# A change to a kernel

A Trainium2 kernel in Tile. Each change is traced through the code before it is run; then its result is given, and at the end why.

## The inputs

From the reference program:

~~~python
D_MODEL = 1024
BATCH = 1
SEQ = 512
DEPTH = 1
CHUNK = 64
Q_BLOCK = 128
NORM_EPS = 1e-6
MASK_VALUE = -1e30
TINY = 1e-30
MIX_WIDTH = D_MODEL
HGRN_HEADS = 4
HGRN_WIDTH = MIX_WIDTH // 4
HGRN_KEY_DIM = HGRN_WIDTH // HGRN_HEADS
HGRN_VAL_DIM = HGRN_WIDTH // HGRN_HEADS
POOL_WINDOWS = (2, 4, 8, 16)
POOL_GROUPS = len(POOL_WINDOWS)
POOL_WIDTH = MIX_WIDTH // 4
POOL_GROUP_DIM = POOL_WIDTH // POOL_GROUPS
FOX_HEADS = 8
FOX_WIDTH = MIX_WIDTH // 2
FOX_HEAD_DIM = FOX_WIDTH // FOX_HEADS
IN_WIDTHS = (HGRN_WIDTH, HGRN_WIDTH, HGRN_WIDTH, HGRN_WIDTH,
             POOL_WIDTH, POOL_WIDTH,
             FOX_WIDTH, FOX_WIDTH, FOX_WIDTH, FOX_WIDTH, FOX_HEADS)
IN_WIDTH = int(sum(IN_WIDTHS))
IN_SPLIT_POINTS = tuple(int(v) for v in np.cumsum(IN_WIDTHS)[:-1])
RWKV_HEAD = 64
RWKV_HEADS = D_MODEL // RWKV_HEAD
RWKV_DIM = RWKV_HEADS * RWKV_HEAD
DECAY_LORA = 64
ICLR_LORA = 64
GATE_LORA = 160
GN_EPS = 64e-5
RWKV_COLS = sum(RWKV_SPLIT)
NSA_HEAD = 64
CONV_W = 3
def setup_inputs(seed=0):
    out = dict(first_inputs(seed))
    for name, value in second_inputs(seed + 1).items():
        if name != "x":
            out[name + "_2"] = value
    return out
def setup_inputs(seed=0):
    import zlib
    import numpy as np
    out = dict(_drawn_inputs(seed))
    spreads = {}
    factors = {'rwkv_a0_2': 2.791, 'rwkv_ln_b_2': 4.801, 'cmp_pos_k_2': 8.0, 'ffn_conv_b_2': 4.124}
    for name, (base, spread) in spreads.items():
        noise = np.random.default_rng([zlib.crc32(name.encode()), seed]).standard_normal(out[name].shape)
        drawn = base * np.exp(spread * noise) if base else spread * noise
        out[name] = __import__('jax').numpy.asarray(drawn.astype(out[name].dtype))
    for name, factor in factors.items():
        out[name] = (out[name] * factor).astype(out[name].dtype)
    return out
~~~

## The kernel

This version passes the check below. Parts that the changes do not touch are left out, as marked.

~~~python
from contextlib import ExitStack
import concourse.bass as bass
import concourse.tile as tile
from concourse import mybir
F32 = mybir.dt.float32
F32R = mybir.dt.float32r
I32 = mybir.dt.int32
U8 = mybir.dt.uint8
AF = mybir.ActivationFunctionType
ALU = mybir.AluOpType
AX = mybir.AxisListType
PSUM = bass.MemoryType.PSUM
T = 512
D = 1024
NT = T // 128
KD = D // 128
EPS = 1e-6
BIG = 1e30
WB = 2
class Prog:
    def __init__(self, tc, ctx, args, out, dbg=None):
        self.tc, self.nc, self.a, self.out = tc, tc.nc, args, out
        self.dbg = dbg or {}
        self.const = ctx.enter_context(tc.tile_pool(name="const", bufs=1))
        self.sb = ctx.enter_context(tc.tile_pool(name="sb", bufs=1))
        self.dram = ctx.enter_context(tc.tile_pool(name="dram", bufs=1, space=bass.MemoryType.DRAM))
        self.ph = None
        self.ps = ctx.enter_context(tc.tile_pool(name="ps", bufs=1, space=PSUM))
    def F(self, name, dt=F32, tag="F"):
        return self.ph.tile([128, T], dt, tag=tag, name=name, bufs=self.bufs[tag])
    def S(self, name, shape, dt=F32, bufs=4):
        return self.sb.tile(list(shape), dt, tag="S_" + name, name=name, bufs=bufs)
    def C(self, shape, dt, name):
        return self.ph.tile(list(shape), dt, tag="C_" + name, name=name, bufs=1)
    def P(self, tag, name, bufs=2, shape=(128, 512)):
        return self.ps.tile(list(shape), F32, tag=tag, name=name, bufs=bufs)
    def affine(self, out, src, pattern, op, fill, base, cm):
        self.nc.gpsimd.affine_select(out=out, in_=src, pattern=pattern, compare_op=op, fill=fill, base=base, channel_multiplier=cm)
    def consts(self):
        nc, const = self.nc, self.const
        z = const.tile([128, 128], F32, name="zer")
        nc.gpsimd.memset(z, 0.0)
        o = const.tile([128, 128], F32, name="onesq")
        nc.gpsimd.memset(o, 1.0)
        self.zero, self.one = z, o
        self.ident = const.tile([128, 128], F32, name="ident")
        self.affine(self.ident, z, [[1, 128]], ALU.not_equal, 1.0, 0, -1)
        blk = const.tile([128, 128], F32, name="blk")
        nc.gpsimd.memset(blk, 0.0)
        nc.gpsimd.memset(blk[0:64, 0:64], 1.0)
        nc.gpsimd.memset(blk[64:128, 64:128], 1.0)
        self.blkr = const.tile([128, 128], F32R, name="blkr")
        nc.vector.tensor_copy(self.blkr, blk)
        self.eps = const.tile([128, 1], F32, name="eps")
        nc.vector.memset(self.eps, EPS)
        self.one1 = o[:, 0:1]
    def columns(self, items, name):
        nc = self.nc
        n = sum(r for _, _, r in items)
        st = self.F("vs" + name)[:, 0:128]
        if any(r * 128 != ap.shape[0] for _, ap, r in items):
            nc.gpsimd.memset(st, 0.0)
        r0 = 0
        offs = {}
        for key, ap, r in items:
            full = ap.shape[0] // 128
            nc.sync.dma_start(out=st[r0:r0 + full, :], in_=ap[0:full * 128].rearrange("(k p) -> k p", p=128))
            rem = ap.shape[0] - full * 128
            if rem:
                nc.sync.dma_start(out=st[r0 + full:r0 + full + 1, 64:64 + rem], in_=ap[full * 128:].unsqueeze(0))
            offs[key] = (r0, r)
            r0 += r
        pt = self.P("pb", "pv" + name)
        nc.tensor.transpose(pt[:, 0:n], st[0:n, :], self.ident[0:n, 0:n])
        t = self.C([128, n], F32, "vt" + name)
        nc.vector.tensor_copy(t, pt[:, 0:n])
        for key, (r, c) in offs.items():
            self.col[key] = t[:, r:r + c]
    def split(self, raw, shape):
        wh = self.sb.tile(list(shape), F32R, tag="wh", name="wh", bufs=WB)
        wl = self.sb.tile(list(shape), F32R, tag="wl", name="wl", bufs=WB)
        self.nc.scalar.activation(wh, raw, AF.Copy)
        self.nc.vector.tensor_tensor(wl, raw, wh.bitcast(F32), op=ALU.subtract)
        return wh, wl
    def wF(self, w, c0, n=128, r0=0, kt=KD):
        raw = self.sb.tile([128, kt, 128], F32, tag="wr", name="wr", bufs=WB)
        if n < 128:
            self.nc.gpsimd.memset(raw, 0.0)
        self.nc.sync.dma_start(out=raw[:, :, 0:n], in_=w[r0:r0 + kt * 128, c0:c0 + n].rearrange("(k p) n -> p k n", p=128))
        return self.split(raw, [128, kt, 128])
    def wT(self, w, r0, c0s, kt=4, n=256):
        raw = self.sb.tile([128, kt, n], F32, tag="wr", name="wrt", bufs=WB)
        o = 0
        for c0, m in c0s:
            self.nc.sync.dma_start(out=raw[:, :, o:o + m], in_=w[r0:r0 + kt * 128, c0:c0 + m].rearrange("(k p) n -> p k n", p=128))
            o += m
        return self.split(raw, [128, kt, n])
    def mm3(self, out, lh, ll, rh, rl, first, last):
        mm = self.nc.tensor.matmul
        mm(out, lhsT=lh, rhs=rh, start=first, stop=False)
        mm(out, lhsT=lh, rhs=rl, start=False, stop=False)
        mm(out, lhsT=ll, rhs=rh, start=False, stop=last)
    def projF(self, w, X, c0, n=128):
        wh, wl = self.wF(w, c0, n)
        p = self.P("pj", "pj")
        for k in range(KD):
            self.mm3(p, wh[:, k], wl[:, k], X[0][k], X[1][k], k == 0, k == KD - 1)
        return p
    def projT(self, w, X, c0s):
        p = [self.P("pj", "pt") for _ in range(2)]
        for kh in range(2):
            wh, wl = self.wT(w, kh * 512, c0s)
            for t in range(NT):
                o = p[t // 2].rearrange("p (a b) -> p a b", b=256)[:, t % 2]
                for k in range(4):
                    kk = kh * 4 + k
                    ts = slice(t * 128, t * 128 + 128)
                    self.mm3(o, X[0][kk][:, ts], X[1][kk][:, ts], wh[:, k], wl[:, k], kk == 0 and t % 2 == 0, kk == KD - 1 and t % 2 == 1)
        return [q.rearrange("p (a b) -> p a b", b=256) for q in p]
    def rstd(self, ss, n, name):
        g = self.nc.gpsimd
        s = self.S("rs0", [128, 1])
        g.tensor_tensor(s, ss[:, 0:1], ss[:, 1:2], op=ALU.add)
        r = self.S("rstd", [128, 1])
        g.tensor_scalar(r, s, 1.0 / n, EPS, op0=ALU.mult, op1=ALU.add)
        r2 = self.S("rstd2", [128, 1])
        g.tensor_tensor(r2, r, self.mhalf, op=ALU.pow)
        return r2
    def bcast(self, g, name):
        t = self.sb.tile([128, D], F32, tag="gb", name=name, bufs=2)
        self.nc.sync.dma_start(out=t, in_=g.to_broadcast([128, D]))
        return t
    def load_x(self, src, t):
        x = [self.F("x") for _ in range(2)]
        for h in range(2):
            self.nc.sync.dma_start(out=x[h], in_=src[t * 128:(t + 1) * 128, h * 512:(h + 1) * 512])
        return x
    def norm_begin(self, g):
        gb = self.bcast(g, "gpre")
        hh = self.sb.tile([128, KD, T], F32R, tag="hh", name="hh", bufs=1)
        hl = self.sb.tile([128, KD, T], F32R, tag="hl", name="hl", bufs=1)
        return gb, hh, hl
    def norm_block(self, N, t, x, tag="pb"):
        nc = self.nc
        gb, hh, hl = N
        ss = self.S("ss", [128, 2])
        for c in range(2):
            sq = self.F("sq")
            nc.scalar.activation(sq, x[c], AF.Square, accum_out=ss[:, c:c + 1])
        r = self.rstd(ss, D, "pre")
        for q in range(2):
            xn = self.F("xn")
            nc.vector.scalar_tensor_tensor(xn, x[q], r, gb[:, q * 512:(q + 1) * 512], op0=ALU.mult, op1=ALU.mult)
            p = self.P(tag, "ptr").rearrange("p (a b) -> p a b", b=128)
            for k in range(4):
# ... lines 156 to 161 left out
    def norm_end(N):
        return [N[1][:, k] for k in range(KD)], [N[2][:, k] for k in range(KD)]
    def hl(self, src, name, eng_l=None, tag="F"):
        h = self.F(name + "h", F32R, tag)
        l = self.F(name + "l", F32R, tag)
        self.nc.scalar.activation(h, src, AF.Copy)
        (eng_l or self.nc.vector).tensor_tensor(l, src, h.bitcast(F32), op=ALU.subtract)
        return h, l
    def blocksum(self, sq, ps):
        h, l = self.hl(sq, "bs", self.nc.gpsimd)
        self.nc.tensor.matmul(ps, lhsT=self.blkr, rhs=h, start=True, stop=False)
        self.nc.tensor.matmul(ps, lhsT=self.blkr, rhs=l, start=False, stop=True)
    def outproj(self, w, kt, X, src, g, dst, N=None):
        nc = self.nc
        gb = self.bcast(g, "gpost")
        tags = ["pj", "pa", "pb", "pc"]
        y = [[self.P(tags[t], f"y{h}") for h in range(2)] for t in range(NT)]
        last = WB
        def step(k, t, wh, wl):
            xh, xl = X(k)
            ts = slice(t * 128, (t + 1) * 128)
            for h in range(2):
                hs = slice(h * 512, (h + 1) * 512)
                self.mm3(y[t][h], xh[:, ts], xl[:, ts], wh[:, hs], wl[:, hs], k == 0, k == kt - 1)
        keep = []
        for k in range(kt):
            raw = self.sb.tile([128, D], F32, tag="wr", name="wo", bufs=WB)
            nc.sync.dma_start(out=raw, in_=w[k * 128:(k + 1) * 128, :])
            wh, wl = self.split(raw, [128, D])
            if k < kt - last:
                for t in range(NT):
                    step(k, t, wh, wl)
            else:
                keep.append((k, wh, wl))
        for t in range(NT):
            x = self.load_x(src, t)
            for k, wh, wl in keep:
                step(k, t, wh, wl)
            ss = self.S("ss", [128, 2])
            for h in range(2):
                jk = self.F("jk")
                nc.scalar.activation(jk, y[t][h], AF.Square, accum_out=ss[:, h:h + 1])
            r = self.rstd(ss, D, "post")
            for h in range(2):
                yn = self.F("yn")
                nc.vector.scalar_tensor_tensor(yn, y[t][h], r, gb[:, h * 512:(h + 1) * 512], op0=ALU.mult, op1=ALU.mult)
                nc.vector.tensor_tensor(x[h], x[h], yn, op=ALU.add)
                nc.sync.dma_start(out=dst[t * 128:(t + 1) * 128, h * 512:(h + 1) * 512], in_=x[h])
            if N is not None:
                self.norm_block(N, t, x, tags[t])
    def silu_gate(self, p, name):
        s = self.F("sg" + name)
        self.nc.scalar.activation(s, p, AF.Sigmoid)
        self.nc.vector.tensor_tensor(s, p, s, op=ALU.mult)
        return s
    def hgrn_masks(self):
# ... lines 218 to 228 left out
        for l in range(8):
            m = self.C([128, 128], U8, f"hm{l}")
            lo, hi = (0.0, 1.0) if l == 0 else (float(1 << (l - 1)), float(1 << l))
            a = self.F("mxa")[:, 0:128]
            nc.vector.tensor_scalar(a, xf, lo, None, op0=ALU.is_ge)
            nc.vector.scalar_tensor_tensor(m, xf, hi, a, op0=ALU.is_lt, op1=ALU.mult)
            self.hm.append(m)
    def log_sigmoid(self, out, z, n, tmp):
        nc = self.nc
        nc.scalar.activation(tmp, z, AF.Abs)
        nc.scalar.activation(tmp, tmp, AF.Exp, scale=-1.0)
        nc.scalar.activation(tmp, tmp, AF.Ln, bias=self.one1[0:n])
        nc.vector.scalar_tensor_tensor(out, z, 0.0, tmp, op0=ALU.min, op1=ALU.subtract)
    def hgrn_pair(self, p, q, k, zf, V):
# ... lines 243 to 252 left out
        for l in range(8):
# ... lines 254 to 261 left out
            else:
                L = 1 << (l - 1)
                nb = T // (2 * L)
                v = lambda x: x.rearrange("p (n l) -> p n l", l=2 * L)
                d = self.F("hgd")
                nc.vector.tensor_tensor(v(d), v(b), v(b)[:, :, L - 1:L].to_broadcast([128, nb, 2 * L]), op=ALU.subtract)
                e = self.F("hge")
                nc.scalar.activation(v(e)[:, :, 0:L], v(d)[:, :, 0:L], AF.Exp, scale=-1.0)
# ... lines 270 to 274 left out
            for h in range(2):
                ps = self.P("pa", "hgs")
                r = slice(64 * h, 64 * h + 64)
                for c in range(NT):
                    cs = slice(c * 128, c * 128 + 128)
                    nc.tensor.matmul(ps[:, cs], lhsT=kx[r, cs], rhs=qx[r, cs], start=True, stop=True)
                w = lambda x: x.rearrange("p (c t) -> p c t", t=128)
                nc.vector.copy_predicated(w(acc[h]), self.hm[l].unsqueeze(1).to_broadcast([128, NT, 128]), w(ps))
# ... lines 283 to 295 left out
        for c in range(NT - 1):
            nc.tensor.transpose(pk[:, c], kb[:, c * 128:c * 128 + 128], self.ident)
        kt = self.F("hgkT").rearrange("p (c t) -> p c t", t=128)
        nc.vector.tensor_copy(kt[:, 0:NT - 1], pk[:, 0:NT - 1])
        o = self.P("pc", "hgo")
        St = None
        for c in range(NT):
            cs = slice(c * 128, c * 128 + 128)
            for h in range(2):
                r = slice(64 * h, 64 * h + 64)
                vh = V[c // 2][:, c % 2, (2 * p + h) * 64:(2 * p + h) * 64 + 64]
                nc.tensor.matmul(o[r, cs], lhsT=vh, rhs=acc[h][:, cs], start=True, stop=(c == 0))
                if c:
                    nc.tensor.matmul(o[r, cs], lhsT=St[r, :], rhs=qb[r, cs], start=False, stop=True)
# ... lines 310 to 322 left out
        sq = self.F("hgsq")
# ... lines 324 to 394 left out
    def fox_consts(self):
        nc = self.nc
        self.mb = self.C([128, 512], F32, "mb")
        nc.gpsimd.memset(self.mb, 0.0)
        self.affine(self.mb, self.mb, [[-1, 512]], ALU.is_ge, BIG, 384, 1)
        s = self.ph.tile([128, 1024], F32, tag="V", name="selt", bufs=2)
        s = s[0:16].rearrange("p (h m) -> p h m", m=128)
        nc.gpsimd.memset(s, 0.0)
        self.affine(s, s, [[1, 8], [0, 128]], ALU.not_equal, 1.0, 0, -1)
        self.affine(s, s, [[1, 8], [0, 128]], ALU.not_equal, 1.0, 8, -1)
        self.sel = self.C([16, 8, 128], F32R, "sel")
        nc.vector.tensor_copy(self.sel, s)
# ... lines 407 to 416 left out
        lo = self.F("flo", F32R)[0:8]
# ... lines 418 to 420 left out
    def fox_head(self, h, Q, K, V, o, odd):
        nc = self.nc
        PTh = self.ph.tile([128, 1664], F32R, tag="PT", name="PTh", bufs=4)
        PTl = self.ph.tile([128, 1664], F32R, tag="PT", name="PTl", bufs=4)
# ... lines 425 to 450 left out
    def fold(self, out, p, odd, cols=None):
        nc = self.nc
        t = self.F("fold")
        lo, hi = slice(0, 64), slice(64, 128)
        a, b = (hi, lo) if odd else (lo, hi)
        nc.scalar.activation(t[a], p[b], AF.Copy)
        nc.vector.tensor_tensor(out[a], p[a], t[a], op=ALU.add)
    def block1(self):
        nc, a = self.nc, self.a
        w = a["w_in"][0]
        N = self.norm_begin(a["pre_norm_g"])
        for t in range(NT):
            self.norm_block(N, t, self.load_x(a["x"][0], t))
        X = self.norm_end(N)
# ... lines 465 to 485 left out
        V = [self.ph.tile([128, 2, 8, 2, 64], F32R, tag="V", name="V", bufs=2) for _ in range(2)]
# ... lines 487 to 498 left out
        for j in range(4):
            pq = self.projF(w, X, 1536 + 128 * j)
            Q = self.stacks(pq, "Q", False, -0.125)
            pk = self.projF(w, X, 2048 + 128 * j)
            K = self.stacks(pk, "K", True)
# ... lines 504 to 515 left out
        M = [], []
        for j, c0 in enumerate([768, 896, 1280, 1408, 3072, 3200, 3328, 3456]):
            g = self.silu_gate(self.projF(w, X, c0), "g")
            nc.vector.tensor_tensor(g, g, mixed[j], op=ALU.mult)
            h, l = self.hl(g, "mx", nc.gpsimd)
            M[0].append(h)
            M[1].append(l)
        N = self.norm_begin(a["norm_mix_pre_2"])
        self.outproj(a["w_out"][0], KD, lambda k: (M[0][k], M[1][k]), a["x"][0], a["post_norm_g"], self.x1, N)
        return self.norm_end(N)
    def rwkv_consts(self):
# ... lines 527 to 550 left out
        self.scr = [[self.dram.tile([2 * 33280], F32, name=f"scr{i}{g}") for i in range(2)] for g in range(2)]
        self.scn = [self.dram.tile([2 * 33280], F32, name=f"scn{g}") for g in range(2)]
# ... lines 553 to 556 left out
        self.oad = self.dram.tile([D, T], F32, name="oad")
    @staticmethod
    def plane(d, e):
        return d.rearrange("(e c q) -> e c q", e=2, c=8)[e, :, 0:4096].rearrange("c (p u) -> p c u", u=64)
    @staticmethod
    def diag(d):
        return d.rearrange("(b r) -> b r", r=1040)[:, 0:1024].rearrange("b (j u) -> b j u", u=64)[:, :, 0:16]
    def mix(self, p, m, tag="F"):
        t = self.F("mixd", tag=tag)
        self.nc.scalar.activation(t, p, AF.Identity, scale=self.omu[:, m:m + 1])
        self.nc.vector.scalar_tensor_tensor(t[:, 1:], p[:, :T - 1], self.col["mu"][:, m:m + 1], t[:, 1:], op0=ALU.mult, op1=ALU.add)
        return t
    def rwkv_lora(self, w, X):
        nc = self.nc
        m = self.mix(self.projF(w, X, 3072), 24)
        nc.scalar.activation(m[0:64], m[0:64], AF.Tanh)
        self.wx = self.F("wx", F32R, "lo")
        self.ax = self.F("ax", F32R, "lo")
        lo, hi = slice(0, 64), slice(64, 128)
        nc.scalar.activation(self.wx[lo], m[lo], AF.Copy)
        nc.scalar.activation(self.ax[hi], m[hi], AF.Copy)
        nc.vector.tensor_tensor(self.wx[hi], m[lo], self.wx[lo].bitcast(F32), op=ALU.subtract)
        nc.vector.tensor_tensor(self.ax[lo], m[hi], self.ax[hi].bitcast(F32), op=ALU.subtract)
        m = self.mix(self.projF(w, X, 3200), 25)
        nc.scalar.activation(m, m, AF.Sigmoid)
        self.gx = self.hl(m, "gx", tag="lo")
        raw = self.sb.tile([128, KD, 128], F32, tag="wr", name="wm", bufs=WB)
        nc.gpsimd.memset(raw, 0.0)
        nc.sync.dma_start(out=raw[:, :, 0:48], in_=w[:, 5920:5968].rearrange("(k p) n -> p k n", p=128))
        nc.sync.dma_start(out=raw[:, :, 64:96], in_=w[:, 3328:3360].rearrange("(k p) n -> p k n", p=128))
        wh, wl = self.split(raw, [128, KD, 128])
        p = self.P("pj", "pj")
        for k in range(KD):
            self.mm3(p, wh[:, k], wl[:, k], X[0][k], X[1][k], k == 0, k == KD - 1)
        m = self.mix(p, 26)
        nc.scalar.activation(m[64:96], m[64:96], AF.Sigmoid)
        self.gt = self.F("gt", F32R, "lo")
        q = [slice(32 * i, 32 * i + 32) for i in range(4)]
        nc.scalar.activation(self.gt[q[0]], m[q[2]], AF.Copy)
        nc.scalar.activation(self.gt[q[2]], m[q[2]], AF.Copy)
        nc.vector.tensor_tensor(self.gt[q[1]], m[q[2]], self.gt[q[2]].bitcast(F32), op=ALU.subtract)
        sg = self.F("sgl")
        nc.scalar.activation(sg[0:48], p[0:48], AF.Sigmoid)
        pt = self.P("pb", "glt")
        for t in range(NT):
            nc.tensor.transpose(pt[:, t * 48:t * 48 + 48], sg[0:48, t * 128:(t + 1) * 128], self.ident[0:48, 0:48])
        self.gates = self.sb.tile([128, NT, 48], F32, tag="gates", name="gates", bufs=1)
        nc.vector.tensor_copy(self.gates, pt[:, 0:NT * 48].rearrange("p (t c) -> p t c", c=48))
    def lora_weights(self, j):
        nc, a = self.nc, self.a
        cs = slice(j * 128, j * 128 + 128)
        w2, a2, g2 = a["rwkv_w2_2"][0], a["rwkv_a2_2"][0], a["rwkv_g2_2"][0]
        raw = self.F("lraw").rearrange("p (i n) -> p i n", i=4)
        for i, src in ((0, w2), (1, a2)):
            for e in range(2):
                nc.sync.dma_start(out=raw[64 * e:64 * e + 64, i], in_=src[:, cs])
        nc.sync.dma_start(out=raw[:, 2], in_=g2[0:128, cs])
        for i in range(3):
            nc.sync.dma_start(out=raw[32 * i:32 * i + 32, 3], in_=g2[128:160, cs])
        h = self.F("lh", F32R, "lp").rearrange("p (i n) -> p i n", i=4)
        l = self.F("ll", F32R, "lp").rearrange("p (i n) -> p i n", i=4)
        nc.scalar.activation(h[:, 0:3], raw[:, 0:3], AF.Copy)
        nc.scalar.activation(h[0:96, 3], raw[0:96, 3], AF.Copy)
        nc.gpsimd.tensor_tensor(l[:, 0:3], raw[:, 0:3], h[:, 0:3].bitcast(F32), op=ALU.subtract)
        nc.gpsimd.tensor_tensor(h[64:96, 3], raw[64:96, 3], h[64:96, 3].bitcast(F32), op=ALU.subtract)
        return h, l
    def rwkv_prep(self, j, r, k, v, L):
        nc, col = self.nc, self.col
        mm = nc.tensor.matmul
        c1 = lambda key: col[key][:, j:j + 1]
        lo, hi = slice(0, 64), slice(64, 128)
        Lh, Ll = L
        p = self.P("pa", "lw")
        mm(p, lhsT=Lh[:, 0], rhs=self.wx, start=True, stop=False)
        mm(p, lhsT=Ll[lo, 0], rhs=self.wx[lo], start=False, stop=True)
        sg = self.F("rsg")
        nc.scalar.activation(sg, p, AF.Sigmoid, bias=c1("w0"))
        p = self.P("pa", "la")
        mm(p, lhsT=Lh[:, 1], rhs=self.ax, start=True, stop=False)
        mm(p, lhsT=Ll[hi, 1], rhs=self.ax[hi], start=False, stop=True)
# ... lines 637 to 644 left out
        nc.scalar.activation(gv, cum, AF.Exp, scale=E5)
        sq = self.F("rsq")
        nc.scalar.activation(sq, k, AF.Square, scale=c1("k_k"))
        p = self.P("pa", "rn")
        self.blocksum(sq, p)
        n2 = self.F("rn2")
        nc.vector.tensor_scalar(n2, p, 1e-24, None, op0=ALU.max)
# ... lines 652 to 664 left out
        self.blocksum(rk, p)
        bon = self.F("rbon", tag="bon")
        nc.vector.tensor_tensor(bon, p, v, op=ALU.mult)
        c4 = lambda x, hf: x[:, hf * 256:(hf + 1) * 256].rearrange("p (c t) -> p c t", t=64)
        st = [[self.F("rst", tag="st").rearrange("p (c x t) -> p c x t", c=4, x=2) for _ in range(2)] for _ in range(2)]
        bk = [self.F("rbk").rearrange("p (c x t) -> p c x t", c=4, x=2) for _ in range(2)]
        for hf in range(2):
            s = st[0][hf]
            nc.vector.scalar_tensor_tensor(s[:, :, 0, 1:64], c4(kk, hf)[:, :, 1:64], -1.0, c4(gi, hf)[:, :, 0:63], op0=ALU.mult, op1=ALU.mult)
            nc.vector.tensor_scalar(s[:, :, 0, 0:1], c4(kk, hf)[:, :, 0:1], -1.0, None, op0=ALU.mult)
            nc.vector.tensor_tensor(s[:, :, 1, :], c4(r, hf), c4(gi, hf), op=ALU.mult)
            nc.sync.dma_start(out=st[1][hf][hi], in_=s[hi])
            for rows, sb, sk in ((lo, 0, 1), (hi, 1, 0)):
                nc.gpsimd.tensor_tensor(bk[hf][rows, :, sb, :], c4(b, hf)[rows], c4(gv, hf)[rows], op=ALU.mult)
                nc.gpsimd.tensor_tensor(bk[hf][rows, :, sk, :], c4(kp, hf)[rows], c4(gv, hf)[rows], op=ALU.mult)
        gc = self.S("gc", [128, 8], bufs=3)
        nc.vector.tensor_copy(gc, gi.rearrange("p (c t) -> p c t", t=64)[:, :, 63])
        nb = self.F("rnb", tag="nb").rearrange("p (c t) -> p c t", t=64)
        ar = self.F("rar", tag="ar").rearrange("p (c t) -> p c t", t=64)
        m = self.cmask
        for hf in range(2):
            cs = slice(4 * hf, 4 * hf + 4)
            for e in range(2):
                own, oth = (lo, hi) if e == 0 else (hi, lo)
                s = st[e][hf]
                p = self.P("pa", "rat").rearrange("p (c x t) -> p c x t", c=4, x=2)
                for c in range(4):
                    mm(p[:, c], lhsT=bk[hf][own, c], rhs=s[own, c], start=True, stop=True)
                nc.vector.tensor_tensor(nb[own, cs], p[own, :, 0, :], m[own, 0:1].to_broadcast([64, 4, 64]), op=ALU.mult)
                nc.vector.tensor_tensor(ar[own, cs], p[own, :, 1, :], m[own, 1:2].to_broadcast([64, 4, 64]), op=ALU.mult)
                nc.vector.tensor_tensor(s[oth], p[oth], m[oth].unsqueeze(1).to_broadcast([64, 4, 2, 64]), op=ALU.mult)
        bkt = [self.F("rbkt", tag="bkt").rearrange("p (c t) -> p c t", t=128) for _ in range(2)]
        for hf in range(2):
            p = self.P("pb", "rbt").rearrange("p (c t) -> p c t", t=128)
            for c in range(4):
                nc.tensor.transpose(p[:, c], bk[hf][:, c].rearrange("p x t -> p (x t)"), self.ident)
            nc.scalar.activation(bkt[hf], p, AF.Copy)
        p = self.P("pb", "rvt").rearrange("p (m h t) -> p m h t", m=4, h=2)
        for i in range(4):
# ... lines 704 to 706 left out
        nc.vector.tensor_scalar(nm, nm, -1.0 / 64, None, op0=ALU.mult)
        sv = [self.F("rsv", tag="sv").rearrange("p (c t) -> p c t", t=64) for _ in range(2)]
        for e in range(2):
            rows = hi if e == 0 else lo
            for x, src in ((0, lo), (1, hi)):
                d = sv[e][rows].rearrange("p (m x) t -> p m x t", x=2)[:, :, x, :]
                nc.vector.tensor_tensor(d, p[src, :, e, :], nm[src, :, e].to_broadcast([64, 4, 64]), op=ALU.add)
        return dict(st=st, nb=nb, ar=ar, bkt=bkt, bon=bon, sv=sv, gc=gc)
    def rwkv_solve(self, j, R):
        nc = self.nc
        mm = nc.tensor.matmul
        nb = R["nb"]
        scn, scr = self.scn[j % 2], self.scr[j % 2]
        for e in range(2):
            nc.sync.dma_start(out=self.plane(scn, e), in_=nb[64 * e:64 * e + 64])
        W = self.F("rW", tag="W")[0:64]
        nc.sync.dma_start(out=W[:, 0:256].rearrange("b (j i) -> b j i", j=16), in_=self.diag(scn))
# ... lines 724 to 726 left out
        U = uu[:, 0:256].rearrange("b (k i) -> b k i", k=16)
# ... lines 728 to 734 left out
        TT = self.F("rTT", tag="TT").rearrange("p (c t) -> p c t", t=64)
        Tm = self.F("rTm", tag="Tm").rearrange("p (c t) -> p c t", t=64)
        for t, src, d in ((TT, U, scr[0]), (Tm, U2, scr[1])):
            nc.sync.dma_start(out=self.diag(d), in_=src)
            for e in range(2):
                nc.sync.dma_start(out=t[64 * e:64 * e + 64], in_=self.plane(d, e))
# ... lines 741 to 744 left out
        for c, r in heads:
            mm(p[r, c], lhsT=nb[r, c], rhs=b4(Tm)[r, c, :, 0:16], start=True, stop=True)
        Z = self.F("rZ", tag="Z").rearrange("p (c t) -> p c t", t=64)
        nc.gpsimd.memset(Z, 0.0)
        nc.vector.tensor_tensor(b4(Z)[:, :, :, 0:16], p, self.m32.unsqueeze(1).to_broadcast([128, 8, 2, 16]), op=ALU.mult)
        p1 = h4(self.P("pa", "rz1"))
        for c, r in heads:
            mm(p1[r, c], lhsT=Z[r, c], rhs=b4(TT)[r, c, :, 16:32], start=True, stop=True)
        p2 = self.P("pb", "rz2")[:, 0:128].rearrange("p (c l) -> p c l", c=8)
        quarters = [(c, slice(64 * e, 64 * e + 32), slice(64 * e + 32, 64 * e + 64)) for c in range(8) for e in range(2)]
        for c, a, _ in quarters:
            mm(p2[a, c], lhsT=TT[a, c, 0:32], rhs=Z[a, c, 0:16], start=True, stop=True)
        d = b4(TT)[:, :, :, 16:32]
        nc.vector.tensor_tensor(d, p1, d, op=ALU.add)
        for e in range(2):
            a = slice(64 * e, 64 * e + 32)
            nc.vector.tensor_tensor(Tm[a, :, 0:16], p2[a], Tm[a, :, 0:16], op=ALU.add)
        p = self.P("pa", "rz")[:, 0:256].rearrange("p (c l) -> p c l", c=8)
        for c, a, b in quarters:
            mm(p[b, c], lhsT=nb[a, c, 32:64], rhs=Tm[a, c, 0:32], start=True, stop=True)
        Z = self.F("rZ", tag="Z").rearrange("p (c t) -> p c t", t=64)
        for e in range(2):
# ... lines 767 to 769 left out
        for c, a, b in quarters:
            mm(p[a, c], lhsT=Z[b, c, 0:32], rhs=TT[b, c, 32:64], start=True, stop=True)
        for e in range(2):
            a = slice(64 * e, 64 * e + 32)
            nc.vector.tensor_copy(TT[a, :, 32:64], p[a])
        R["TT"] = TT
    def rwkv_chain(self, R):
        nc = self.nc
        mm = nc.tensor.matmul
        lo, hi = slice(0, 64), slice(64, 128)
        st, sv, gc, ar, bkt, TT = R["st"], R["sv"], R["gc"], R["ar"], R["bkt"], R["TT"]
        nc.gpsimd.memset(sv[0][lo, 0, :], 0.0)
        nc.gpsimd.memset(sv[1][hi, 0, :], 0.0)
        py = self.P("pc", "ry")
        Sg = None
        both = ((0, lo), (1, hi))
        for c in range(8):
            hf, cc = c // 4, c % 4
            ts = slice(c * 64, c * 64 + 64)
            px = self.P("pb", "rx")[:, 0:64]
            for e, rows in both:
                mm(px[rows], lhsT=st[e][hf][:, cc, 0, :], rhs=sv[e][:, c, :], start=True, stop=True)
            xs = self.S("rxs", [128, 64], bufs=2)
            nc.scalar.activation(xs, px, AF.Copy)
            for e, rows in both:
                mm(py[rows, ts], lhsT=sv[e][:, c, :], rhs=st[e][hf][:, cc, 1, :], start=True, stop=False)
            pa = self.P("pb", "rsa")[:, 0:64]
            for e, rows in both:
                mm(pa[rows], lhsT=TT[rows, c], rhs=xs[rows], start=True, stop=True)
            nc.scalar.activation(sv[0][lo, c, :], pa[lo], AF.Copy)
            nc.vector.tensor_copy(sv[1][hi, c, :], pa[hi])
            for e, rows in both:
                mm(py[rows, ts], lhsT=sv[e][rows, c, :], rhs=ar[rows, c], start=False, stop=True)
            if c == 7:
                break
            pS = self.P("pb", "rS")[:, 0:64]
            for e, rows in both:
                mm(pS[rows], lhsT=bkt[hf][:, cc, rows], rhs=sv[e][:, c, :], start=True, stop=True)
            g = gc[:, c:c + 1]
            Sp = self.S("rSp", [128, 64], bufs=2)
            dst = ((sv[0][lo, c + 1, :], lo), (sv[1][hi, c + 1, :], hi), (Sp, slice(0, 128)))
            for d, rows in dst:
                if Sg is None:
                    nc.vector.tensor_scalar(d, pS[rows], g[rows], None, op0=ALU.mult)
                else:
                    nc.vector.scalar_tensor_tensor(d, pS[rows], g[rows], Sg[rows], op0=ALU.mult, op1=ALU.add)
            Sg = self.S("rSg", [128, 64], bufs=2)
            nc.gpsimd.tensor_scalar(Sg, Sp, gc[:, c + 1:c + 2], 0.0, op0=ALU.mult, op1=ALU.add)
        return py
    def rwkv_post(self, j, y, bon, L):
        nc, col = self.nc, self.col
        mm = nc.tensor.matmul
        c1 = lambda key: col[key][:, j:j + 1]
        sq = self.F("ysq")
        nc.scalar.activation(sq, y, AF.Square)
        p = self.P("pa", "yv")
        self.blocksum(sq, p)
        rs = self.F("yrs")
        nc.scalar.activation(rs, p, AF.Ln, scale=1.0 / 64, bias=self.gneps)
        nc.scalar.activation(rs, rs, AF.Exp, scale=-0.5)
        o = self.F("yo")
        nc.vector.scalar_tensor_tensor(o, y, c1("ln_w"), rs, op0=ALU.mult, op1=ALU.mult)
        nc.vector.scalar_tensor_tensor(o, o, c1("ln_b"), bon, op0=ALU.add, op1=ALU.add)
        p = self.P("pa", "yg")
        Lh, Ll = L
        self.mm3(p, Lh[:, 2], Ll[:, 2], self.gx[0], self.gx[1], True, False)
        mm(p, lhsT=Lh[0:96, 3], rhs=self.gt[0:96], start=False, stop=True)
        nc.vector.tensor_tensor(o, p, o, op=ALU.mult)
        nc.sync.dma_start(out=self.oad[j * 128:(j + 1) * 128, :], in_=o)
    def rwkv(self, w, X):
        self.rwkv_consts()
        self.rwkv_lora(w, X)
        for j in range(8):
            L = self.lora_weights(j)
            r, k, v = [self.mix(self.projF(w, X, i * 1024 + j * 128), i * 8 + j, "M") for i in range(3)]
            R = self.rwkv_prep(j, r, k, v, L)
            self.rwkv_solve(j, R)
            py = self.rwkv_chain(R)
            self.rwkv_post(j, py, R["bon"], L)
    def nsa_consts(self):
        nc, const = self.nc, self.const
        i = self.F("di", I32)
# ... lines 852 to 861 left out
    def compress_in(self, p):
# ... lines 863 to 865 left out
        for g in range(2):
            for x in range(2):
                src = pv[64 * g:64 * g + 64, :, x]
                dst = s[64 * x:64 * x + 64, g, :]
                if x == g:
                    nc.scalar.activation(dst, src, AF.Copy)
                else:
                    nc.vector.tensor_copy(dst, src)
        return s
    def compress(self, st, pos, w1, w2):
# ... lines 876 to 883 left out
        W = []
        for i in range(2):
            raw = self.sb.tile([128, KD, 128], F32, tag="wr", name="cw1", bufs=WB)
            nc.sync.dma_start(out=raw, in_=w1[i * 1024:(i + 1) * 1024].rearrange("(k p) n -> p k n", p=128))
            W.append(raw)
        p = self.P("pc", "chid")
        ph = p[:, 0:128].rearrange("p (a m) -> p a m", a=2)
        hd = self.F("chd")
        pb = self.P("pb", "cpb")
# ... lines 893 to 896 left out
        for a in range(2):
            for jj in range(16):
                rhs = st[a][:, :, jj:jj + 241:8]
                mm(ph[:, a, 0:62].rearrange("p (g n) -> p g n", g=2), lhsT=W[jj // 8][:, jj % 8], rhs=rhs, start=(jj == 0), stop=(jj == 15))
        hv = hd[:, 0:124].rearrange("p (a m) -> p a m", a=2)
        nc.scalar.activation(hv, ph[:, :, 0:62], AF.Gelu_apprx_tanh, bias=bias)
        return hd
    def nsa_compress(self, w, X):
        nc, a = self.nc, self.a
        mm = nc.tensor.matmul
        hid = []
        for c0, s in ((4384, "k"), (4640, "v")):
            st = [self.compress_in(self.projF(w, X, c0 + 128 * i)) for i in range(2)]
            hid.append(self.compress(st, a[f"cmp_pos_{s}_2"][0], a[f"cmp_w1_{s}_2"][0], None))
        w2 = self.F("cw2")
        for i in range(2):
# ... lines 913 to 916 left out
        kc = [self.sb.tile([128, 4, 32], F32R, tag=f"kc{i}", name="kc", bufs=1) for i in range(2)]
# ... lines 918 to 925 left out
        vc = self.sb.tile([32, 4, 2, 64], F32R, tag="vc", name="vc", bufs=1)
# ... lines 927 to 931 left out
    def nsa_values(self, w, X, hf):
        nc = self.nc
        pp = self.projT(w, X, [(5152 + 128 * hf, 128), (5664 + 128 * hf, 128)])
        V = [[self.F("nv", F32R, "sv").rearrange("p (t x d) -> p t x d", t=4, x=2) for _ in range(2)] for _ in range(2)]
        for b in range(2):
            for g in range(2):
                for i in range(2):
                    src = pp[i][:, :, b * 128 + g * 64:b * 128 + g * 64 + 64]
                    dh = V[b][g][:, 2 * i:2 * i + 2, 0]
                    nc.scalar.activation(dh, src, AF.Copy)
                    nc.vector.tensor_tensor(V[b][g][:, 2 * i:2 * i + 2, 1], src, dh.bitcast(F32), op=ALU.subtract)
        return V
    def nsa_group(self, g, Q, K, V):
        nc = self.nc
        mm = nc.tensor.matmul
        lo, hi = slice(0, 64), slice(64, 128)
        tb = [self.F("ntb", tag="bkt") for _ in range(4)]
        tc_ = self.F("ntc").rearrange("p (h i n) -> p h i n", h=4, i=4)
# ... lines 950 to 953 left out
        for i in range(NT):
# ... lines 955 to 1001 left out
            nc.vector.tensor_tensor(rs, rs, gate[:, :, 0:1], op=ALU.mult)
            nc.vector.tensor_tensor(sc[:, 1], sc[:, 1], rs.to_broadcast([128, 4, 32]), op=ALU.mult)
            p = self.P("pb", "nptc")
            for h in range(4):
# ... lines 1006 to 1012 left out
            mm(o, lhsT=lv, rhs=tl, start=False, stop=True)
            for e, own, oth in ((0, lo, hi), (1, hi, lo)):
                t = self.F("nfo")[:, 0:256].rearrange("p (a t) -> p a t", a=2)
                ov = o.rearrange("p (a e t) -> p a e t", a=2, e=2)
# ... lines 1017 to 1019 left out
    def nsa(self, w, X):
        self.nsa_consts()
        self.nsa_compress(w, X)
        self.OB = [self.F("OB", tag=g) for g in ("ar", "TT", "nb", "Tm") for _ in range(2)]
        for hf in range(2):
            ks = self.stacks(self.projF(w, X, 4896 + 128 * hf), "nk", True, tag="st")
            kw = self.stacks(self.projF(w, X, 5408 + 128 * hf), "nk", True, tag="st")
            V = self.nsa_values(w, X, hf)
            for g in range(2):
                Q = []
# ... lines 1030 to 1032 left out
    def block2a(self, X):
        w = self.a["w_in_2"][0]
        self.rwkv(w, X)
        self.nsa(w, X)
        self.obd = self.dram.tile([D, T], F32, name="obd")
        for k in range(KD):
            self.nc.sync.dma_start(out=self.obd[k * 128:(k + 1) * 128, :], in_=self.OB[k])
    def block2b(self, X):
        nc, a = self.nc, self.a
        w = a["w_in_2"][0]
        XA, XB = [], []
        for dst, src in ((XA, self.oad), (XB, self.obd)):
            for k in range(KD):
                t = self.F("xr")
                nc.sync.dma_start(out=t, in_=src[k * 128:(k + 1) * 128, :])
                dst.append(self.hl(t, "xa", nc.gpsimd, "H"))
        XA = [[x[i] for x in XA] for i in range(2)]
        XB = [[x[i] for x in XB] for i in range(2)]
        M = [], []
        for j in range(KD):
            s = []
            for c0 in (0, 1024):
                t = self.F("zg", tag="G")
                nc.scalar.activation(t, self.projF(w, X, 5968 + c0 + 128 * j), AF.Sigmoid)
                s.append(t)
            t, u = s
# ... lines 1059 to 1066 left out
        N = self.norm_begin(a["norm_ffn_pre_2"])
        self.x2 = self.dram.tile([T, D], F32, name="x2")
        self.outproj(a["w_out_2"][0], KD, lambda k: (M[0][k], M[1][k]), self.x1, a["norm_mix_post_2"], self.x2, N)
        return self.norm_end(N)
    def conv(self, p, j):
        nc = self.nc
        w = lambda i: self.col[f"cw{i}"][:, j:j + 1]
        t = self.F("cv")
        nc.scalar.activation(t, p, AF.Identity, scale=w(2), bias=self.col["cb"][:, j:j + 1])
        for i, d in ((1, 1), (0, 2)):
            nc.vector.scalar_tensor_tensor(t[:, d:], p[:, :T - d], w(i), t[:, d:], op0=ALU.mult, op1=ALU.add)
        return t
    def ffn(self, X):
        nc, a = self.nc, self.a
        w = a["ffn_up_2"][0]
        H = []
        for j in range(22):
            g = self.conv(self.projF(w, X, 128 * j), j)
            nc.scalar.activation(g, g, AF.Silu)
            v = self.conv(self.projF(w, X, 2816 + 128 * j), 22 + j)
            nc.gpsimd.tensor_tensor(v, v, g, op=ALU.mult)
            H.append(self.hl(v, "act", nc.gpsimd, "H"))
        self.outproj(a["ffn_down_2"][0], 22, lambda k: H[k], self.x2, a["norm_ffn_post_2"], self.out[0])
    def setup(self):
        nc, a, const = self.nc, self.a, self.const
        pass
        self.ones512 = self.C([128, 512], F32, "ones512")
        nc.vector.memset(self.ones512, 1.0)
        self.seg128 = self.C([128, 512], F32, "seg128")
        nc.vector.memset(self.seg128, 1.0)
        nc.vector.memset(self.seg128.rearrange("p (c t) -> p c t", t=128)[:, :, 0:1], 0.0)
        self.columns([("hgrn_norm_g", a["hgrn_norm_g"][0], 2), ("pool_scale", a["pool_scale"][0], 2)], "a")
        self.foxb = self.C([8, 1], F32, "foxb")
        nc.sync.dma_start(out=self.foxb, in_=a["fox_f_bias"].rearrange("o h -> h o"))
    def setup2(self):
        nc, a, const = self.nc, self.a, self.const
        self.columns([("mu", a["rwkv_mu_2"][0], 27)] + [(k, a[f"rwkv_{k}_2"][0], 8) for k in ("w0", "a0", "k_k", "k_a", "ln_w", "ln_b")]
                     + [("r_k", a["rwkv_r_k_2"][0].rearrange("h d -> (h d)"), 8)], "b")
        self.omu = self.C([128, 27], F32, "omu")
        nc.vector.tensor_scalar(self.omu, self.col["mu"], -1.0, 1.0, op0=ALU.mult, op1=ALU.add)
        self.oka = self.C([128, 8], F32, "oka")
        nc.vector.tensor_scalar(self.oka, self.col["k_a"], -1.0, 1.0, op0=ALU.mult, op1=ALU.add)
    def setup3(self):
        a = self.a
        self.columns([("cw0", a["ffn_conv_w_2"][0, 0], 44), ("cw1", a["ffn_conv_w_2"][0, 1], 44)], "c")
        self.columns([("cw2", a["ffn_conv_w_2"][0, 2], 44), ("cb", a["ffn_conv_b_2"][0], 44)], "d")
    def run(self):
        tc, nc = self.tc, self.nc
        self.x1 = self.dram.tile([T, D], F32, name="x1")
        self.col = {}
        self.mhalf = self.const.tile([128, 1], F32, name="mhalf")
        nc.vector.memset(self.mhalf, -0.5)
        self.consts()
        self.bufs = dict(F=32)
        with tc.tile_pool(name="ph1", bufs=1) as self.ph:
            X = self.block1()
        self.bufs = dict(F=18, st=8, M=6, sv=4, bkt=4, ar=2, TT=2, nb=2, Tm=2, bon=2, Z=2, W=2, lo=5, lp=4)
        with tc.tile_pool(name="ph2", bufs=1) as self.ph:
            self.setup2()
            self.block2a(X)
        self.bufs = dict(F=10, H=48, G=4)
        with tc.tile_pool(name="ph3", bufs=1) as self.ph:
            self.setup3()
            X = self.block2b(X)
            self.ffn(X)
_INS = [
    "x", "lower_bounds", "pre_norm_g", "w_in", "hgrn_norm_g", "fox_f_bias", "pool_w", "pool_scale", "w_out",
    "post_norm_g", "norm_mix_pre_2", "norm_mix_post_2", "norm_ffn_pre_2", "norm_ffn_post_2", "w_in_2",
    "rwkv_mu_2", "rwkv_w0_2", "rwkv_w2_2", "rwkv_a0_2", "rwkv_a2_2", "rwkv_g2_2", "rwkv_k_k_2", "rwkv_k_a_2",
    "rwkv_r_k_2", "rwkv_ln_w_2", "rwkv_ln_b_2", "cmp_pos_k_2", "cmp_w1_k_2", "cmp_w2_k_2", "cmp_pos_v_2",
    "cmp_w1_v_2", "cmp_w2_v_2", "w_branch_rwkv_2", "w_branch_nsa_2", "w_out_2", "ffn_up_2", "ffn_conv_w_2",
    "ffn_conv_b_2", "ffn_down_2",
]
_OUTS = [((1, 512, 1024), "float32")]
def program(tc, args, out, dbg=None):
    with ExitStack() as ctx:
        Prog(tc, ctx, args, out, dbg).run()
def kernel(**inputs):
# ... lines 1145 to 1151 left out
    for name in _INS:
        a = _np.ascontiguousarray(inputs[name])
        arrays[f"in_{name}_dram"] = a
        args[name] = nc.dram_tensor(f"in_{name}_dram", a.shape, _mybir.dt.from_np(a.dtype), kind="ExternalInput").ap()
    outs = []
    for i, (shape, dtype) in enumerate(_OUTS):
        dt = _mybir.dt.from_np(_np.dtype(dtype))
        outs.append(nc.dram_tensor(f"out_{i}_dram", shape, dt, kind="ExternalOutput").ap())
# ... lines 1160 to 1164 left out
~~~

## The check

Each version is built for the chip and then run in the instruction-level simulator with its race detector on. The run must end, and the outputs must be finite and agree with the reference within bounds. A version can fail by a data race, a semaphore race, a deadlock, NaN or inf, wrong values, a read of memory that it has not written, or a refusal by the build. The simulator fills memory that was never written with NaN and refuses most reads of bytes that still belong to an earlier tile. Tile gives a tile its slot at its first write; tiles of one tag take their slots in the order in which the code first writes them, while other ready work may be reordered; a deadlock over slots is found when the kernel is built.

## Change 1, to the kernel above

~~~diff
--- before.py
+++ after.py
@@ -86,13 +86,13 @@
         raw = self.sb.tile([128, kt, 128], F32, tag="wr", name="wr", bufs=WB)
         if n < 128:
             self.nc.gpsimd.memset(raw, 0.0)
-        self.nc.sync.dma_start(out=raw[:, :, 0:n], in_=w[r0:r0 + kt * 128, c0:c0 + n].rearrange("(k p) n -> p k n", p=128))
+        self.nc.scalar.dma_start(out=raw[:, :, 0:n], in_=w[r0:r0 + kt * 128, c0:c0 + n].rearrange("(k p) n -> p k n", p=128))
         return self.split(raw, [128, kt, 128])
     def wT(self, w, r0, c0s, kt=4, n=256):
         raw = self.sb.tile([128, kt, n], F32, tag="wr", name="wrt", bufs=WB)
         o = 0
         for c0, m in c0s:
-            self.nc.sync.dma_start(out=raw[:, :, o:o + m], in_=w[r0:r0 + kt * 128, c0:c0 + m].rearrange("(k p) n -> p k n", p=128))
+            self.nc.scalar.dma_start(out=raw[:, :, o:o + m], in_=w[r0:r0 + kt * 128, c0:c0 + m].rearrange("(k p) n -> p k n", p=128))
             o += m
         return self.split(raw, [128, kt, n])
     def mm3(self, out, lh, ll, rh, rl, first, last):
@@ -127,7 +127,7 @@
         g.tensor_tensor(r2, r, self.mhalf, op=ALU.pow)
         return r2
     def bcast(self, g, name):
-        t = self.sb.tile([128, D], F32, tag="gb", name=name, bufs=2)
+        t = self.ph.tile([128, D], F32, tag="gb", name=name, bufs=2)
         self.nc.sync.dma_start(out=t, in_=g.to_broadcast([128, D]))
         return t
     def load_x(self, src, t):
@@ -186,7 +186,7 @@
         keep = []
         for k in range(kt):
             raw = self.sb.tile([128, D], F32, tag="wr", name="wo", bufs=WB)
-            nc.sync.dma_start(out=raw, in_=w[k * 128:(k + 1) * 128, :])
+            nc.scalar.dma_start(out=raw, in_=w[k * 128:(k + 1) * 128, :])
             wh, wl = self.split(raw, [128, D])
             if k < kt - last:
                 for t in range(NT):
@@ -606,13 +606,13 @@
         nc, a = self.nc, self.a
         cs = slice(j * 128, j * 128 + 128)
         w2, a2, g2 = a["rwkv_w2_2"][0], a["rwkv_a2_2"][0], a["rwkv_g2_2"][0]
-        raw = self.F("lraw").rearrange("p (i n) -> p i n", i=4)
+        raw = self.F("lraw", tag="lr").rearrange("p (i n) -> p i n", i=4)
         for i, src in ((0, w2), (1, a2)):
             for e in range(2):
-                nc.sync.dma_start(out=raw[64 * e:64 * e + 64, i], in_=src[:, cs])
-        nc.sync.dma_start(out=raw[:, 2], in_=g2[0:128, cs])
+                nc.scalar.dma_start(out=raw[64 * e:64 * e + 64, i], in_=src[:, cs])
+        nc.scalar.dma_start(out=raw[:, 2], in_=g2[0:128, cs])
         for i in range(3):
-            nc.sync.dma_start(out=raw[32 * i:32 * i + 32, 3], in_=g2[128:160, cs])
+            nc.scalar.dma_start(out=raw[32 * i:32 * i + 32, 3], in_=g2[128:160, cs])
         h = self.F("lh", F32R, "lp").rearrange("p (i n) -> p i n", i=4)
         l = self.F("ll", F32R, "lp").rearrange("p (i n) -> p i n", i=4)
         nc.scalar.activation(h[:, 0:3], raw[:, 0:3], AF.Copy)
@@ -820,14 +820,14 @@
         nc, col = self.nc, self.col
         mm = nc.tensor.matmul
         c1 = lambda key: col[key][:, j:j + 1]
-        sq = self.F("ysq")
+        sq = self.F("ysq", tag="yt")
         nc.scalar.activation(sq, y, AF.Square)
         p = self.P("pa", "yv")
         self.blocksum(sq, p)
-        rs = self.F("yrs")
+        rs = self.F("yrs", tag="yt")
         nc.scalar.activation(rs, p, AF.Ln, scale=1.0 / 64, bias=self.gneps)
         nc.scalar.activation(rs, rs, AF.Exp, scale=-0.5)
-        o = self.F("yo")
+        o = self.F("yo", tag="yt")
         nc.vector.scalar_tensor_tensor(o, y, c1("ln_w"), rs, op0=ALU.mult, op1=ALU.mult)
         nc.vector.scalar_tensor_tensor(o, o, c1("ln_b"), bon, op0=ALU.add, op1=ALU.add)
         p = self.P("pa", "yg")
@@ -1117,10 +1117,10 @@
         self.mhalf = self.const.tile([128, 1], F32, name="mhalf")
         nc.vector.memset(self.mhalf, -0.5)
         self.consts()
-        self.bufs = dict(F=32)
+        self.bufs = dict(F=31)
         with tc.tile_pool(name="ph1", bufs=1) as self.ph:
             X = self.block1()
-        self.bufs = dict(F=18, st=8, M=6, sv=4, bkt=4, ar=2, TT=2, nb=2, Tm=2, bon=2, Z=2, W=2, lo=5, lp=4)
+        self.bufs = dict(lr=1, yt=3, F=14, st=8, M=6, sv=4, bkt=4, ar=2, TT=2, nb=2, Tm=2, bon=2, Z=2, W=2, lo=5, lp=4)
         with tc.tile_pool(name="ph2", bufs=1) as self.ph:
             self.setup2()
             self.block2a(X)
~~~

### Trace

1. The diff, hunk by hunk.
- `wF`, `wT`: the weight loads into tag "wr" move from `nc.sync` to `nc.scalar`.
- `bcast`: tile "gb" ([128, 1024] F32, bufs 2) moves from pool `sb` to the current phase pool `ph`.
- `outproj`: the "wo" load moves to `nc.scalar`.
- `lora_weights`: `raw` moves from tag "F" to tag "lr"; its loads move to `nc.scalar`.
- `rwkv_post`: "ysq", "yrs", "yo" move from tag "F" to tag "yt".
- `run`: phase 1 F goes 32 to 31; phase 2 F goes 18 to 14, with `lr=1` and `yt=3` added.

2. Queue moves. `self.nc.scalar.dma_start(out=raw[:, :, 0:n], ...)` is a plain F32 to F32 copy, with no cast and no accumulate. The Trainium skill's DMA page lists ACT beside SP as an issuer of hardware-generated DMAs, so the operand is legal. Descriptors: `wF` has 128 partitions × 8 rows of 512 B, 1024 runs over 16 engines, 64 each, far below 65,535. Readers are `activation(wh, raw, AF.Copy)` and the vector subtract; both have tile dependencies on the load, which Tile turns into semaphore waits. The `memset(raw, 0.0)` for n < 128 precedes on gpsimd and is a tracked write to the same tile. No order is taken from queue position.

3. Could the scalar queue block itself? A load of weight k+2 into "wr" waits for slot release: the readers of weight k, one of them the scalar Copy, earlier in scalar's program, the other a vector subtract. The subtract writes `wl`, whose slot (bufs 2) waits for the matmuls of weight k-2 or so. Those matmuls write PSUM "pj" (bufs 2), released by scalar or vector evacuations. Question: can the load sit on scalar ahead of an evacuation that it needs transitively? Tile schedules in an order in which a slot is taken only when free in the scheduled order: a release follows all accessors placed earlier. An engine's stream is then a piece of one global order, and every wait points backwards in it. A wait on an earlier instruction of that order cannot form a cycle across engines. Only slot exhaustion remains, taken below.

4. `bcast` in `ph`. Who calls it: `norm_begin` and `outproj`. Phase 1: `norm_begin(a["pre_norm_g"])` takes gb slot 0; `norm_begin(a["norm_mix_pre_2"])` slot 1; `outproj`'s "gpost" the third, taking slot 0 after the first norm's blocks end. Those blocks are over before block1's projections. Second and third live together: two slots, enough.
Phase 2: `block2a` prints no `bcast`. Phase 3: `norm_begin(norm_ffn_pre_2)`, `outproj` gpost, then `ffn`'s outproj gpost: three, first two live together, the third after the first two's readers finish. Enough.
Does a gb tile outlive its phase? `return self.norm_end(N)` gives `N[1]` and `N[2]`, which are `hh`, `hl`, still in `sb`. `N[0]`, gb, is not returned. `norm_block(N, t, x, tags[t])` runs inside `outproj`, before the `with` closes. So no later-phase read reaches gb. Reuse of phase 1's bytes by phase 2 is the pool release that already covers the F tiles.

5. Space, in KiB per partition. An F tile is 512 × 4 = 2 KiB; gb is 2 × 4 = 8 KiB.
- `sb`: minus 8 in all phases.
- Phase 1: F 32 to 31 is minus 2, plus gb 8: net with sb, minus 2.
- Phase 2: F 18 to 14 is minus 8; lr 1 and yt 3 add 8; net 0, and sb minus 8.
- Phase 3: F 10, H 48, G 4 unchanged, plus gb 8, sb minus 8: net 0.
No phase grows, so space holds given that the prior version fit, `bufs` being the only counts changed.

6. New tags. `F` reads `self.bufs[tag]`; "lr" and "yt" exist only in the phase 2 dict. `lora_weights` and `rwkv_post` are called only from `rwkv`, inside phase 2. No KeyError. The rearrange `"p (i n) -> p i n", i=4` on 512 columns is unchanged.

7. "lr" with 1 slot. For j, raw is written by eight loads and read by the two Copy activations and two gpsimd subtracts. j+1 takes the slot after those. They write `h`, `l` in "lp" (bufs 4): two per j, so j and j+1 fit; j+2's wait for `rwkv_post(j)`'s `mm3(p, Lh[:, 2], ...)`, which precedes in code. raw[96:128, 3] is not loaded, but reads of column 3 stop at 96: `raw[0:96, 3]`, `raw[64:96, 3]`. Closed.

8. "yt" with 3 slots: ysq, yrs, yo per j, one each. ysq(j+1) waits for ysq(j)'s readers, the `blocksum` hl split; yrs(j+1) for the first `scalar_tensor_tensor`; yo(j+1) for the store to `oad`. All are earlier in code. `blocksum`'s "bsh", "bsl" still come from "F". No cycle.

9. F at 14 in phase 2: is there a point with more than 14 F tiles live in program order? Since slots are taken in code order, a tile needs its 14th predecessor in "F" to be dead.
`rwkv_prep` is the heavy user. After lraw left: printed F names rsg, rsq, bsh, bsl, rn2, rk-side tiles, rbk twice, with some in lines 637 to 644 and 652 to 664. Long-lived: `gi`, `gv`, `kk`, `kp`, `b` are read up to the `bk` loops, `gi` once more after them, by the copy into `gc`. `r`, `k`, `v` are "M", `bon` its own tag. From gv to rbk the printed F allocations are rsq, bsh, bsl, rn2, a few hidden, then bsh, bsl (second blocksum), rbk, rbk. The live set at the rbk pair is about kk, kp, b, gi, gv plus two: seven. The oldest of the five must lie within 14 allocations of the second rbk; the hidden lines are partly left out, so the exact distance is not formable.
If slots are freed individually rather than as a ring, seven live of 14 leaves ample space.

10. After prep: rbk is last read by the "rbt" transposes. `rwkv_solve` prints W, TT, Tm, Z on own tags, with possible F use at 724 to 734. `rwkv_post`'s F use falls to two per j. Before, lraw and three y tiles came from the 18; now 4 tiles left with 4 slots, so the remaining tenants keep 14 where at most lraw's one and y's three had competed.

11. F in nsa: `hd` from `compress` and "cw2" live together with `compress_in` tiles; "ntc", "nfo" and stacks' temporaries. No lraw or y tile is there, so nsa sees 18 fall to 14. `nsa_compress`: two hd, cw2, then four compress_in tiles if tagged F, of which two live at once. Printed count about six. `nsa_group` has 950 to 1001 left out: sc, rs, gate, masks are unseen. `OB`, `Q`, `V`, `ks`, `ntb` sit on "ar", "st", "sv", "bkt" and the like. The printed lines do not show more than 14 live. Also `setup2`'s columns tile and `rwkv_consts` use few.

12. F at 31 in phase 1. block1's final live set: M holds 8 pairs "mxh", "mxl" = 16 F, and mixed[0..7] another 8 before they are consumed: about 24 at the peak, plus g, sg. In `outproj`, 16 plus x pairs, jk, yn, sq, xn: with x 2, jk, yn, sq, xn about 8 to 10, below 31. As mixed dies as M grows by two, the peak at j=7 is 14 + 1 + g + two: about 18; at j=0 it is 8 + 3. Fits.

13. Weighing. Queue moves, gb's new pool and the new tags close on printed lines. The riskiest change is F=14 in phase 2, most exposed in `nsa_group` and `rwkv_prep`, partly left out; the lines printed show seven or so live. The forecast is a pass, with a slot deadlock as the leading alternative.

Verdict before the run: it passes the check (chance of passing: 75 in 100).

### Result

The version passed the check.

## Why change 1 passed

A near version deadlocked:

~~~text
DeadlockException: Deadlock detected!
Tile gpost_2801 (needed by I-2802, InstDMACopy from kernel.py::131) is waiting for a slot of tag 'gb' of pool 'sb' (bufs=1); all of that tag's slots are held by gpre_2797.
Tile wr_3501 (needed by I-3502, InstDMACopy from kernel.py::89) is waiting for a slot of tag 'wr' (without tag= or offset=, a tile's tag is its name) of pool 'sb' (bufs=2); all of that tag's slots are held by wm_3402, wr_3467.
Tile wh_3406 (needed by I-3408, InstActivation from kernel.py::82) is waiting for a slot of tag 'wh' (without tag= or offset=, a tile's tag is its name) of pool 'sb' (bufs=2); all of that tag's slots are held by wh_3324, wh_3365.
[cut]
~~~

From that version to this one:

~~~diff
--- before.py
+++ after.py
@@ -128,5 +128,5 @@
         return r2
     def bcast(self, g, name):
-        t = self.sb.tile([128, D], F32, tag="gb", name=name, bufs=1)
+        t = self.ph.tile([128, D], F32, tag="gb", name=name, bufs=2)
         self.nc.sync.dma_start(out=t, in_=g.to_broadcast([128, D]))
         return t
@@ -1118,5 +1118,5 @@
         nc.vector.memset(self.mhalf, -0.5)
         self.consts()
-        self.bufs = dict(F=32)
+        self.bufs = dict(F=31)
         with tc.tile_pool(name="ph1", bufs=1) as self.ph:
             X = self.block1()
~~~

The easiest place to break is `bcast`. `norm_begin(a["norm_mix_pre_2"])` writes a "gb" tile. `outproj` then writes "gpost" under the same tag, while the first is still needed: `self.norm_block(N, t, x, tags[t])` reads it inside the `t` loop, on the `x[h]` that "gpost" has just helped to make through `yn`. Two "gb" tiles must therefore be live together. In this version `self.ph.tile([128, D], F32, tag="gb", name=name, bufs=2)` holds both; the passing kernel had `bufs=2` in `sb`.

The near version had `bufs=1`. Its message says gpost_2801 waits for 'gb', held by gpre_2797. The holder is freed only after `norm_block`, which needs gpost: a cycle. The waits on 'wr' and 'wh' are likely work stuck behind it. That a slot is free only after all its tile's accessors is how Tile releases a tile; the message itself names only the holder.

The move to `ph` is safe because `norm_end` returns only `N[1]` and `N[2]`, which stay in `sb`. In phase 1 the pools change by -2 KiB for F, +8 KiB for "gb" in `ph` and -8 KiB in `sb`.

On a chip. No chip run of this version is shown, and a pass in the simulator leaves that open.

The trace in hindsight. Step 4 decided it: "Second and third live together: two slots, enough." That is the cycle the near version met with one slot. Step 12's "about 24 at the peak" is false: as mixed[j] dies, the trips hold at most 14 + 1 + 3 = 18, as the same step later counts; its "g, sg" are one tile, the one that `silu_gate` returns. Steps 9 and 11 rest on left-out lines; "Printed count about six" is a guess, and step 12 does not see the pool and fox lines. Step 9's "a tile needs its 14th predecessor in "F" to be dead" is false: a tile takes any free slot of its tag, so "If slots are freed individually" is the case that holds. Step 11 sets "cw2" beside the `compress_in` tiles, but in code order it is written after both `compress` calls have read them. The result settles that 14 slots in phase 2 and 31 in phase 1 suffice to build and run. Step 13 ranked F=14 as the riskiest, which no run shows as such.

To carry over. When a tile's pool or `bufs` changes, list which tiles of its tag are live together, following a tile held across a callee, and check that the slots cover them and that no tile is read after its new pool closes.
